# A change to a kernel

A Trainium2 kernel in Tile. Each change is traced through the code before it is run; then its result is given, and at the end why.

## The inputs

From the reference program:

~~~python
D_MODEL = 2048
BATCH = 1
SEQ = 512
DEPTH = 1
CHUNK = 64
N_META = 16
D_RWKV = 1024
RWKV_HEAD = 64
N_RWKV_HEADS = D_RWKV // RWKV_HEAD
D_DECAY_LORA = 64
D_AAA_LORA = 64
D_CONV = 1024
CONV_GROUP = 64
CONV_WIDTH = 3
RMS_EPS = 1e-6
LNX_EPS = 64e-5
RW_COLS = 4 * D_RWKV + D_DECAY_LORA + D_AAA_LORA
CV_COLS = 4 * D_CONV
IN_COLS = RW_COLS + CV_COLS
D_MIX = D_RWKV + D_CONV
kernel_name = "hymba_rwkv7_shortconv_block"
_drawn_inputs = setup_inputs
def setup_inputs(seed: int = 0) -> dict:
    key = jax.random.key(seed)
    ks = jax.random.split(key, 20)
    f32 = jnp.float32
    x = jax.random.normal(ks[0], (BATCH, SEQ, D_MODEL), f32)
    meta_tokens = jax.random.normal(ks[1], (N_META, D_MODEL), f32)
    norm_in_g = 1.0 + 0.05 * jax.random.normal(ks[2], (DEPTH, D_MODEL), f32)
    w_in = jax.random.normal(ks[3], (DEPTH, D_MODEL, IN_COLS), f32) * D_MODEL ** -0.5
    mu_shift = jax.random.uniform(ks[4], (DEPTH, RW_COLS), f32)
    w0 = jax.random.uniform(ks[5], (DEPTH, D_RWKV), f32, minval=-6.0, maxval=1.0)
    w_lora_up = jax.random.normal(ks[6], (DEPTH, D_DECAY_LORA, D_RWKV), f32) * D_DECAY_LORA ** -0.5
    a0 = 0.1 * jax.random.normal(ks[7], (DEPTH, D_RWKV), f32)
    a_lora_up = jax.random.normal(ks[8], (DEPTH, D_AAA_LORA, D_RWKV), f32) * D_AAA_LORA ** -0.5
    k_k = 0.85 + 0.05 * jax.random.normal(ks[9], (DEPTH, D_RWKV), f32)
    k_a = 1.0 + 0.05 * jax.random.normal(ks[10], (DEPTH, D_RWKV), f32)
    r_k = 0.1 * jax.random.normal(ks[11], (DEPTH, N_RWKV_HEADS, RWKV_HEAD), f32)
    lnx_g = 1.0 + 0.05 * jax.random.normal(ks[12], (DEPTH, D_RWKV), f32)
    lnx_b = 0.01 * jax.random.normal(ks[13], (DEPTH, D_RWKV), f32)
    conv_w = jax.random.normal(ks[14], (DEPTH, CONV_WIDTH, D_CONV), f32) * CONV_WIDTH ** -0.5
    w_out = jax.random.normal(ks[15], (DEPTH, D_MIX, D_MODEL), f32) * D_MIX ** -0.5
    norm_f_g = 1.0 + 0.05 * jax.random.normal(ks[16], (D_MODEL,), f32)
    return {"x": x, "meta_tokens": meta_tokens, "norm_in_g": norm_in_g, "w_in": w_in,
            "mu_shift": mu_shift, "w0": w0, "w_lora_up": w_lora_up, "a0": a0,
            "a_lora_up": a_lora_up, "k_k": k_k, "k_a": k_a, "r_k": r_k,
            "lnx_g": lnx_g, "lnx_b": lnx_b, "conv_w": conv_w, "w_out": w_out,
            "norm_f_g": norm_f_g}
def setup_inputs(seed=0):
    import zlib
    import numpy as np
    out = dict(_drawn_inputs(seed))
    spreads = {}
    factors = {'w_lora_up': 3.754,
     'a0': 5.063,
     'k_k': 12.272,
     'k_a': 3.761,
     'lnx_g': 3.981,
     'lnx_b': 28.445}
    for name, (base, spread) in spreads.items():
        noise = np.random.default_rng([zlib.crc32(name.encode()), seed]).standard_normal(out[name].shape)
        drawn = base * np.exp(spread * noise) if base else spread * noise
        out[name] = __import__('jax').numpy.asarray(drawn.astype(out[name].dtype))
    for name, factor in factors.items():
        out[name] = (out[name] * factor).astype(out[name].dtype)
    return out
~~~

## The kernel

This version passes the check below. Parts that the changes do not touch are left out, as marked.

~~~python
from contextlib import ExitStack, nullcontext
import numpy as np
import concourse.bass as bass
import concourse.tile as tile
from concourse import mybir
from concourse._compat import with_exitstack
F32 = mybir.dt.float32
F32R = mybir.dt.float32r
I32 = mybir.dt.int32
AF = mybir.ActivationFunctionType
ALU = mybir.AluOpType
AX = mybir.AxisListType
PSUM = bass.MemoryType.PSUM
DRAM = bass.MemoryType.DRAM
P = 128
DM = 2048
KT = DM // P
SEQ = 512
META = 16
L = SEQ + META
CH = 64
NCH = SEQ // CH + 1
LP = NCH * CH
NPAIR = 8
HW = 258
# ... lines 26 to 31 left out
V_N = 129
BLK = CH * 16 + 16
OPW = 9 * CH
O_AR, O_KK, O_BR, O_X, O_V, O_B, O_K = 0, 128, 256, 320, 384, 448, 512
# ... lines 36 to 48 stand in the diff
    c[:, C_ID : C_ID + P] = np.eye(P)
    s = np.arange(CH)[:, None]
    t = np.arange(CH)[None, :]
    strict = (s < t).astype(np.float32)
# ... lines 53 to 64 left out
    q = s // 16
    z16 = ((q % 2 == 0) & (t // 16 == q + 1)).astype(np.int32)
    m[:CH] = m[CH:] = z16
    return c, m
# ... lines 69 to 97 stand in the diff
    wp = ctx.enter_context(tc.tile_pool(name="wp", bufs=3))
    pvt = cp.tile([P, V_N], F32, name="pvt")
    cs = cp.tile([P, C_N], F32, name="cs")
    ms = cp.tile([P, CH], I32, name="ms")
    mhalf = cp.tile([P, 8], F32, name="mhalf")
    nc.gpsimd.memset(mhalf, -0.5)
    ident = cs[:, C_ID : C_ID + P]
    gmask = cs[:, C_GM : C_GM + 256].rearrange("p (h c) -> p h c", h=2)
    opd = [dp.tile([NCH * P * OPW], F32, tag=f"opd{j}", name=f"opd{j}", bufs=1) for j in range(NPAIR)]
    rbd = [dp.tile([P, SEQ], F32, tag=f"rbd{j}", name=f"rbd{j}", bufs=1) for j in range(NPAIR)]
# ... lines 108 to 137 stand in the diff
        return w_in[m, :, 1024 * k : 1024 * k + 1024]
    halves, form_of = [], {}
    for item in plan:
        form_of[item] = len(halves)
        what, i = item[0], item[1] if len(item) > 1 else 0
        if what in tile_of:
# ... lines 144 to 164 stand in the diff
        hi = wp.tile([P, 512], F32R, tag="hi", name=f"wh{q}", bufs=6)
        lo = wp.tile([P, 512], F32R, tag="lo", name=f"wl{q}", bufs=6)
        nc.scalar.copy(hi, rq)
# ... lines 168 to 187 stand in the diff
        if kind == "load":
            t = started[item] = take_slot(f"wr{item}")
# ... lines 190 to 222 stand in the diff
            j = state["next"]
            for job in [job for job in jobs if job[1] <= j]:
                start(job)
            slot = None
            if isinstance(halves[j], tuple):
                raw, slot = summed(halves[j])
            else:
                if j >= 8 and j < N_IN:
                    raw = slot = started.pop(j)
                else:
                    raw = chain.get(j - N_IN) if j >= N_IN else None
                    if raw is None:
                        raw = slot = take_slot(f"wr{j}", 3)
                    state["dma"] = nc.sync.dma_start(raw, halves[j]).ins
# ... lines 237 to 247 stand in the diff
    ph1 = ExitStack()
    xp = ph1.enter_context(tc.tile_pool(name="xp", bufs=1))
    xh = xp.tile([P, KT, L], F32R, name="xh")
    xl = xp.tile([P, KT, L], F32R, name="xl")
    rs = xp.tile([P, L], F32, name="rs")
    la = cq.tile([P, 2, L], F32R, name="la")
# ... lines 254 to 256 left out
    hl = cp.tile([P, 2, 8], F32, name="hl")
    smask = cq.tile([P, NCH, CH], F32, name="smask")
    pm = ph1.enter_context(tc.tile_pool(name="pm", bufs=4, space=PSUM))
    pz = ph1.enter_context(tc.tile_pool(name="pz", bufs=2, space=PSUM))
    pi = ph1.enter_context(tc.tile_pool(name="pi", bufs=1, space=PSUM))
    scr_x = [dp.tile([SCR], F32, tag=f"sx{b}", name=f"sx{b}", bufs=1) for b in range(2)]
    tp = ph1.enter_context(tc.tile_pool(name="tp", bufs=1))
    ph3 = ExitStack()
    fp = ph3.enter_context(tc.tile_pool(name="fp", bufs=1))
    fh = fp.tile([P, KT // 2, HW], F32R, name="fh")
    fl = fp.tile([P, KT // 2, HW], F32R, name="fl")
    def tr(name, dt=F32):
        return cq.tile([P, LP], dt, tag="tr", name=name, bufs=5)
    def tm(name):
        return tp.tile([P, LP], F32, tag="tm", name=name, bufs=3)
    def side_tile(name):
        return tp.tile([P, 2 * HW], F32, tag="cw", name=name, bufs=2)
    warm = tp.tile([P, 1], F32, name="warm")
    nc.gpsimd.memset(warm, 0.0)
    cold = tp.tile([P, 512], F32, tag="tm", name="cold", bufs=3)
    nc.vector.memset(cold, 0.0)
    pwarm = pi.tile([P, 512], F32, tag="ser", name="pwarm")
    for _ in range(2):
        nc.tensor.matmul(pwarm, cold[:, 0:P], cold, start=True, stop=True)
    accd = cq.tile([P, L], F32, tag="k", name="accd")
    raw = {}
# ... lines 283 to 301 left out
    def square_x(kt, first=False):
# ... lines 303 to 326 left out
    raw[0], raw[1] = fr[0][:, KT + P : F0], fr[2][:, 4 * P : F1]
# ... lines 328 to 401 left out
    def steps(ps, ranges, k4, q, ks=range(4), rs_=range(2)):
        hi, lo = quarters[q]
        for r, (a, b) in enumerate(ranges):
            if r not in rs_:
                continue
            for k in ks:
                kt = 4 * k4 + k
                w = slice(k * P, (k + 1) * P)
                for n, (ww, xx) in enumerate(((hi, xh), (hi, xl), (lo, xh))):
                    nc.tensor.matmul(
                        ps[r], ww[:, w], xx[:, kt, a:b], start=(kt == 0 and n == 0), stop=(kt == KT - 1 and n == 2)
                    )
                    yield (b - a) * 0.43
    def banks(ranges, name, pool, tag):
        return [pool.tile([P, b - a], F32, tag=tag, name=f"ps_{name}_{r}") for r, (a, b) in enumerate(ranges)]
    def main(f, ranges, name):
        prefetch(f + 4)
        ps = banks(ranges, name, pm, "main")
        for k4 in range(4):
            if k4 == 1:
                prefetch(f + 5)
            yield from steps(ps, ranges, k4, 2 * f + k4)
        return ps
    ROWS = {k: slice(8 * k, 8 * k + 8) for k in range(2)}
# ... lines 426 to 433 stand in the diff
        f = form_of[item]
        prefetch(f + 4)
        xs = [x[:, :, 2 * s : HW] for x in LEFTS[prod]]
        for q in range(2):
            hi, lo = quarters[2 * f + q]
            for k in range(4):
                kt, w = 4 * q + k, slice(k * P, (k + 1) * P)
                for n, (ww, x) in enumerate(((hi, xs[0]), (hi, xs[1]), (lo, xs[0]))):
                    nc.tensor.matmul(
                        bank, ww[:, w], x[:, kt], start=(kt == 0 and n == 0), stop=(kt == 7 and n == 2)
                    )
                    yield (HW - 2 * s) * 0.43
    def settle(h, g, op, temp, name):
        for n in range(4):
            ks = slice(2 * n, 2 * n + 2)
            t = two(temp(f"{name}{n}"), 0)[:, :, 0 : h.shape[2]]
            op(t, ks)
            nc.scalar.copy(h[:, ks], t)
            nc.vector.tensor_tensor(out=g[:, ks], in0=t, in1=h[:, ks].bitcast(F32), op=ALU.subtract)
    def two(t, s):
# ... lines 454 to 589 stand in the diff
            nc.vector.tensor_tensor(out=dst[:, a - base : b - base], in0=p, in1=rs[:, a:b], op=ALU.mult)
    def shift_full(ps, m, name, dst):
        pr = cq.tile([P, L + 1], F32, tag="pr", name=f"pr_{name}", bufs=2)
        nc.gpsimd.memset(pr[:, 0:1], 0.0)
        scaled(FULL, ps, pr, -1)
        sh = tm(f"sh_{name}")[:, 0:L]
        nc.scalar.activation(sh, pr[:, 0:L], AF.Copy, scale=col(V_MU, m))
# ... lines 597 to 600 left out
    def shift_real(ps, m, name, dst):
        pr = cq.tile([P, L + 1], F32, tag="pr", name=f"pr_{name}", bufs=2)
# ... lines 603 to 610 left out
    def gate(g, name, th=None):
        th = tm(f"th_{name}")[:, 0:SEQ] if th is None else th
        nc.scalar.activation(th, g, AF.Tanh, scale=0.5)
        nc.vector.scalar_tensor_tensor(out=g, in0=th, scalar=1.0, in1=g, op0=ALU.add, op1=ALU.mult)
# ... lines 615 to 626 left out
        return tc.issue_after(state.pop(what)) if what in state else nullcontext()
    def use(what, i, ps):
        if what == "lora":
            use_lora(ps)
        elif what in ("k", "v"):
# ... lines 632 to 635 left out
        elif what in ("r", "g"):
# ... lines 637 to 646 left out
        elif what == "h":
# ... lines 648 to 653 left out
            cv = side_tile(f"cv{i}")[:, 0:SEQ]
# ... lines 655 to 673 left out
        else:
            cv = got["h", i]
# ... lines 676 to 683 left out
    ready = set()
    direct = {}
# ... lines 686 to 708 left out
    def mains():
# ... lines 710 to 724 left out
        for k4 in range(1, 4):
            for n, (ps, rg) in enumerate(four):
# ... lines 727 to 731 left out
                if (k4, n) == (3, 3):
                    yield from steps(ps, rg, k4, 2 * h + k4 % 2, range(2))
# ... lines 734 to 736 left out
                    yield from steps(ps, rg, k4, 2 * h + k4 % 2, range(2, 4))
                    continue
                for r in range(2 if n < 3 else 1):
                    if (k4, n, r) == (3, 2, 1):
                        token_scale(yb, 0)
                    yield from steps(ps, rg, k4, 2 * h + k4 % 2, range(4), (r,))
        use("r", 0, pc)
        use("B", 0, pd)
        for item in plan[4:]:
            what = item[0]
# ... lines 747 to 754 stand in the diff
            rg = FULL if what in ("k", "v") else REAL if what in ("B", "gc") else TAIL
            ps = yield from main(f, rg, f"{what}{i}")
# ... lines 757 to 764 stand in the diff
    def later(ns, fn):
        pending.append((clock[0] + ns, fn))
        pending.sort(key=lambda e: e[0])
    def run_pending(upto):
        while pending and pending[0][0] <= upto:
            fn = pending.pop(0)[1]
            with tc.issue_after(state["dma"]):
                fn()
    def step():
        t = next(flow, None)
        if t is None:
            run_pending(float("inf"))
        else:
            clock[0] += t
            run_pending(clock[0])
        return t
    def fill(ns):
        while ns > 0:
            seen = len(ready)
            t = step()
            if t is None:
                return
            ns -= t
# ... lines 788 to 793 stand in the diff
        t = tr(name)
        nc.gpsimd.memset(t[:, META:CH], pad)
        hi, lo = up
        for a, b in ((0, 272), (272, L)):
            z = pz.tile([P, b - a], F32, tag="tz", name=f"{name}_{a}")
            nc.tensor.matmul(z, hi[:, j], la[:, j, a:b], start=True, stop=False)
            nc.tensor.matmul(z, lo[:, j], la[:, j, a:b], start=False, stop=True)
            with tc.high_priority(offset=AHEAD):
                if a == 0:
                    nc.scalar.activation(t[:, 0:META], z[:, 0:META], AF.Tanh, bias=w0, scale=0.5)
                    nc.scalar.activation(t[:, CH : 5 * CH], z[:, META:272], AF.Tanh, bias=w0, scale=0.5)
                else:
                    nc.scalar.activation(t[:, 5 * CH : LP], z, AF.Tanh, bias=w0, scale=0.5)
# ... lines 807 to 812 left out
    def lora_up(i):
        raw = cq.tile([P, 2, P], F32, tag="lur", name=f"lur{i}")
# ... lines 815 to 820 left out
    def split(t, name, n):
        hi = tr(f"{name}_h", F32R)[:, 0:n]
        lo = tr(f"{name}_l", F32R)[:, 0:n]
        nc.scalar.copy(hi, t)
        nc.vector.tensor_tensor(out=lo, in0=t, in1=hi.bitcast(F32), op=ALU.subtract)
        return hi, lo
# ... lines 827 to 841 left out
    def prepare(i):
# ... lines 843 to 858 left out
        nc.scalar.activation(e2, cc, AF.Exp, scale=-ALPHA)
# ... lines 860 to 884 left out
        nc.scalar.activation(sq, k, AF.Square, scale=col(V_KK, i))
# ... lines 886 to 945 left out
        NB = 8 * NCH
# ... lines 947 to 960 left out
        prod = tr(f"prod{i}")[0:NB, 0:512]
        tt = cq.tile([NB, 64], F32, tag="tt", name=f"tt{i}")
# ... lines 963 to 967 left out
        for m in (2, 4, 8):
            for b in range(16 // (2 * m)):
                o = b * 2 * m
                pq = prod[:, : m * m * m].rearrange("p (i j k) -> p i j k", i=m, j=m)
# ... lines 972 to 1023 left out
        return dict(gt=gt, xT=xT, xo=xo, i=i)
    def invert(two):
        first = two[0]["i"]
# ... lines 1027 to 1123 left out
    def recur(ch):
# ... lines 1125 to 1128 left out
        for c in range(NCH):
            last = c == NCH - 1
# ... lines 1131 to 1195 left out
            if not last:
                new = ch.tile([P, NPAIR, CH], F32, tag="st", name=f"st{c}", bufs=2)
                scale = dd[:, c].unsqueeze(2).to_broadcast([P, NPAIR, CH])
# ... lines 1199 to 1206 left out
    def norm(ch, zs, c):
# ... lines 1208 to 1210 left out
        def spread(j):
# ... lines 1212 to 1224 left out
        nc.vector.tensor_tensor(out=yc, in0=yc, in1=spread(3), op=ALU.mult)
        nc.vector.transpose(yt, yc.rearrange("p j s -> p (j s)"))
        def put():
            for b in range(4):
                nc.sync.dma_start(
                    bass.AP(
                        tensor=yd.tensor,
                        offset=yd.offset + (b // 2) * NPAIR * CH * SEQ + (c - 1) * CH + 32 * (b % 2),
                        ap=[[SEQ, 32], [32 * SEQ, 2 * NPAIR], [1, 32]],
                    ),
                    yt[32 * b : 32 * b + 32].rearrange("p (t s) -> p t s", s=32),
# ... lines 1236 to 1259 stand in the diff
    gp = pt.enter_context(tc.tile_pool(name="gp", bufs=1, side="right", reuse_waits="tile"))
    parts = {}
    HT = SEQ // 2
    T0, T1 = slice(0, HT), slice(HT, SEQ)
    def split_mix(j):
        n = HT if j < NPAIR else SEQ
        parts[j] = [pp.tile([P, n], F32R, name=f"m{a}{j}") for a in range(2)]
# ... lines 1267 to 1274 stand in the diff
                o = ((1 - h if place[j] == NPAIR - 1 else h) * NPAIR + place[j]) * CH
                nc.sync.dma_start(raw[hs], yd[o : o + CH])
            for x, w, z, o in ((raw, 0, rb, ALU.mult), (raw, 1, gg, ALU.add)):
                nc.vector.scalar_tensor_tensor(
                    out=raw, in0=x, scalar=hl[:, w, j : j + 1], in1=z, op0=o, op1=(ALU.add, ALU.mult)[w]
                )
        elif j not in direct:
            nc.sync.dma_start(raw, mixd[j])
        nc.scalar.copy(mh, raw[:, 0:n])
        nc.vector.tensor_tensor(out=ml, in0=raw[:, 0:n], in1=mh.bitcast(F32), op=ALU.subtract)
    forms = {"S3": (0, T1), "S5": (0, T0), "S1": (2, T1), "S4": (2, T0)}
    def quarter(k, tk, q):
        return mix[2 * k + q][:, :, tk]
    def sums(q):
        a11, a21, a12, a22 = quarter(0, T0, q), quarter(0, T1, q), quarter(1, T0, q), quarter(1, T1, q)
        nc.vector.tensor_tensor(out=a22, in0=a22, in1=a21, op=ALU.subtract)
# ... lines 1291 to 1320 stand in the diff
    po = ctx.enter_context(tc.tile_pool(name="po", bufs=8, space=PSUM, reuse_waits="tile"))
    ssq = pw.tile([P, 4, 5], F32, name="ssq")
    fv = pw.tile([P, 4, 3], F32, name="fv")
    sform = {
        (f, q): [pw.tile([P, 4, HT], F32R, tag=f"{f}{q}{a}", name=f"{f}{q}{a}") for a in range(2)]
        for q in range(2) for f in forms
    }
    xa = [pw.tile([P, 1024], F32, name=f"xa{t}") for t in range(4)]
    def split_form(f, q):
        k, tk = forms[f]
        x = mix[k + q][:, :, tk]
        hi, lo = sform[f, q]
        nc.scalar.copy(hi, x)
        nc.vector.tensor_tensor(out=lo, in0=x, in1=hi.bitcast(F32), op=ALU.subtract)
    LEFT = {"M1": 0, "M2": T0, "M7": "S3", "Q6": "S5", "P5": "S1", "P4": T1, "M3": "S4"}
    units = []
    for half in range(2):
        units += [(half, "M1", g) for g in range(4)]
        units += [(half, prod, g) for g in range(4) for prod in ("P5", "M7", "M3", "Q6")]
        ends = ("P4", 0), ("P4", 1), ("M2", 0), ("P4", 2), ("M2", 1), ("P4", 3), ("M2", 2), ("M2", 3)
        units += [(half, prod, g) for prod, g in sorted(ends, key=lambda e: half and e[0] == "M2")]
    U = {unit: u for u, unit in enumerate(units)}
    right, straight = {}, {}
    def left(prod, jj, part, s):
        w = LEFT[prod]
        tk = slice(s * P, (s + 1) * P)
        if isinstance(w, str):
            return sform[w, jj // 4][part][:, jj % 4, tk]
        if w == 0:
            return parts[jj][part][:, tk]
        return parts[NPAIR + jj][part][:, w][:, tk]
# ... lines 1352 to 1358 stand in the diff
        t = wp.tile([P, 1024], F32, tag=f"raw{state['wo'] % 3}", name=f"wo{half}{k}{col}{g}", bufs=1)
        state["wo"] += 1
        state["dma"] = nc.sync.dma_start(t, rows_of(half, k, col, g)).ins
        straight[half, k, col, g] = t
    def add_by_transfer(half, k, col, g):
        nc.gpsimd.dma_start(chain[g], rows_of(half, k, col, g), accum_op=ALU.add)
    def add(t, *block):
        x, y = straight[block], t()
        nc.vector.tensor_tensor(out=y, in0=y, in1=x, op=ALU.add)
    def split_unit(unit, t, home=None):
        for q in range(2):
            rq = t()[:, q * 512 : (q + 1) * 512]
            if home is None:
# ... lines 1372 to 1383 left out
    def squares(t, n, part=None):
# ... lines 1385 to 1392 left out
        half, prod, g = unit
# ... lines 1394 to 1402 left out
    def close(half, prod, z):
        n = 2 * half
        if prod == "M1":
            shared[:] = [pw.tile([P, 512], F32, tag=f"sh{s}", name=f"sh{half}{s}") for s in range(2)]
        for s in range(2):
            d, p, t = shared[s], z[s], 2 + s
            if prod == "M1":
                nc.scalar.copy(d, p)
                onto(s, n, p, ALU.add)
            elif prod == "P5":
                onto(t, n + 1, p, ALU.subtract)
                onto(s, n + 1, p, ALU.subtract)
            elif prod == "M7":
                onto(t, n + 1, p, ALU.subtract)
                onto(t, n, p, ALU.add)
            elif prod == "M3":
                onto(s, n + 1, p, ALU.subtract)
            elif prod == "Q6":
                nc.vector.tensor_tensor(out=d, in0=d, in1=p, op=ALU.add)
                for r, c, op in ((t, n, ALU.add), (t, n + 1, ALU.subtract), (s, n + 1, ALU.subtract)):
                    onto(r, c, d, op)
                squares(t, n + 1)
                squares(s, n + 1)
            elif prod == "P4":
                onto(t, n, p, ALU.add)
                squares(t, n)
            else:
                onto(s, n, p, ALU.add)
                squares(s, n)
# ... lines 1432 to 1437 left out
    def load_xb(m):
        xb.append(pp.tile([P, 4, 512], F32, tag=f"R{2 + m}", name=f"xb{m}"))
        c = 1024 + 512 * m
        behind(xb[m], xtok[:, c : c + 512].rearrange("(t p) c -> p t c", p=P))
    def load_gain():
        gfs.append(pp.tile([P, 4, 512], F32, tag="R0", name="gfb").rearrange("p a b -> p (a b)"))
# ... lines 1444 to 1447 left out
    def load_home(g):
        request(1, 1, 0, g)
        f = ("S1", "S3", "S4", "S5")[g]
        tiles = [
            pw.tile([P, 4, HT], F32R, tag=f"{f}0{a}", name=f"home{g}{a}").rearrange("p a b -> p (a b)") for a in range(2)
        ]
        split_unit(
            (1, "M2", g), passing(1, 1, 0, g),
# ... lines 1456 to 1459 left out
    def chained(g):
        return lambda: chain[g]
    for half in range(2):
        o = 28 * half
# ... lines 1464 to 1472 stand in the diff
                at(o + g - 2, split_unit, (1, "M1", g), chained(g))
            at(max(o + g, b - 5), add_by_transfer, half, 0, 1, g)
            at(b - (6 if g else 5), request, half, 0, 1, g)
            at(b - (4 if g else 5), request, half, 1, 1, g)
            at(b - 2, split_unit, (half, "P5", g), chained(g))
            at(b - 1, add, passing(half, 0, 1, g), half, 1, 1, g)
            at(b - 1, split_unit, (half, "M7", g), passing(half, 0, 1, g))
            at(b, split_unit, (half, "M3", g), passing(half, 1, 1, g))
# ... lines 1481 to 1508 left out
        half, prod, g = unit
# ... lines 1510 to 1549 left out
        nc.scalar.activation(here(t, 0), here(t, 0), AF.Copy, scale=r)
# ... lines 1551 to 1555 left out
    with tc.manual_schedule(engines={mybir.EngineType.DVE, mybir.EngineType.Activation, mybir.EngineType.Pool}):
        end = po.tile([P, 512], F32, tag="o", name="end")
# ... lines 1558 to 1572 left out
        for part in range(2):
            cols = slice(256 * part, 256 * part + 256)
            for jj in range(8):
                hi, lo = right[(1, "M2", jj // 2), jj % 2]
                for n, (m, w) in enumerate(((0, hi), (0, lo), (1, hi))):
                    nc.tensor.matmul(
                        ends[part], left("M2", jj, m, 1), w[:, cols], start=(jj == 0 and n == 0), stop=(jj == 7 and n == 2)
                    )
            h = here(1, 2)[:, cols]
            nc.vector.tensor_tensor(out=h, in0=h, in1=ends[part], op=ALU.add)
            squares(1, 2, part)
            gain(1, 2, nc.vector, cols)
            if part == 0:
                finish(0, (2, 0, 3))
# ... lines 1587 to 1593 stand in the diff
    hres = np.concatenate([np.asarray(i["meta_tokens"]), x], 0)
    xt = hres.reshape(L, KT, P).transpose(2, 1, 0)
    w = np.asarray(i["w_in"])[0].reshape(KT, P, 65, P).transpose(2, 1, 0, 3).reshape(65, P, DM)
    w, xv, xo = np.array(w), slice(16, 32), slice(0, NPAIR)
    w[xv] = w[xv].reshape(16, P, KT, 2, CH)[:, :, :, ::-1].reshape(16, P, DM)
    wo = np.array(np.asarray(i["w_out"])[0].reshape(KT, 2, CH, 4, 512))
# ... lines 1600 to 1603 left out
    def swapped(a, first, last):
        a = np.array(cols(a))
        a[:, first:last] = np.roll(a[:, first:last], CH, 0)
        return a
    cw = np.asarray(i["conv_w"])[0]
# ... lines 1609 to 1618 left out
    first = [w[m, :, 0:512].reshape(P, 4, P) for m in (32, 8, 0, 33)]
# ... lines 1620 to 1626 left out
def kernel(**inputs):
# ... lines 1628 to 1631 left out
    for name, a in _layout(inputs).items():
        a = np.ascontiguousarray(a)
        arrays[f"in_{name}_dram"] = a
        args.append(
            nc.dram_tensor(f"in_{name}_dram", a.shape, mybir.dt.from_np(a.dtype), kind="ExternalInput").ap()
        )
    args.append(nc.dram_tensor("out_0_dram", (SEQ, DM), F32, kind="ExternalOutput").ap())
# ... lines 1639 to 1642 left out
~~~

## The check

Each version is built for the chip and then run in the instruction-level simulator with its race detector on. The run must end, and the outputs must be finite and agree with the reference within bounds. A version can fail by a data race, a semaphore race, a deadlock, NaN or inf, wrong values, a read of memory that it has not written, or a refusal by the build. The simulator fills memory that was never written with NaN and refuses most reads of bytes that still belong to an earlier tile. Tile gives a tile its slot at its first write; tiles of one tag take their slots in the order in which the code first writes them, while other ready work may be reordered; a deadlock over slots is found when the kernel is built.

## Change 1, to the kernel above

~~~diff
--- before.py
+++ after.py
@@ -36,13 +36,16 @@
 SCR = NCH * 8 * BLK + 64
 FW = dict(
     evac=34, start=1062, lora=2200, gram=8000, gram_b=13500, gram2=5500, misc=2000, v=2000, vt=1000, solve=24500, solve_first=30000,
-    tr=3200, lev=3000, cp=4200, out=1500, begin=19500, p=2900, u=2900, s=5200, last=3700, mix=2600,
+    tr=3200, lev=3000, cp=4200, out=1500, begin=19500, p=4300, u=4300, s=7800, last=3700, mix=2600,
 )
 AHEAD, WEIGHTS = 6000, 3000
-DIRECT, BRIDGE, FIRST = (0, 1, 2, 3, 4), 5, (6, 7)
 SPREAD = (
-    "v0 k1 r1 v1 g0 g1 k2 r2 v2 k3 r3 v3 160 g2 260 760 g3 460 161 C0 261 761 k4 461 r4 v4 k5 r5 v5 "
-    "170 g4 270 770 g5 470 k6 171 r6 271 v6 771 k7 471 r7 v7 750 g6 751 g7"
+    "v0 k1 r1 v1 F6 g0 g1 k2 110 r2 210 610 v2 410 111 k3 211 611 r3 411 v3 120 "
+    "220 g2 620 k4 420 121 221 r4 621 k5 421 130 230 v4 630 r5 430 131 v5 231 631 g3 "
+    "431 140 g4 240 640 k6 440 r6 141 241 k7 641 v6 441 150 250 r7 650 v7 450 151 g5 "
+    "251 651 g6 451 g7 F5 C0 510 511 520 h0 521 530 531 540 gc0 541 550 551 S3 C6 710 "
+    "711 720 721 h6 730 731 740 B6 741 750 751 F3 gc6 310 311 320 C7 321 330 331 340 h7 "
+    "341 350 351 B7 gc7"
 )
 def _constants():
     c = np.zeros((P, C_N), np.float32)
@@ -69,29 +72,6 @@
 @with_exitstack
 def hymba_kernel(ctx: ExitStack, tc: tile.TileContext, xt, xtok, front, w_in, w_out, pv, lup, cst, msk, gf, out):
     nc = tc.nc
-    MEM={}
-    class W:
-        def __init__(s_,p,name,bufs): s_.p,s_.n,s_.b=p,name,bufs
-        def __enter__(s_): s_.q=s_.p.__enter__(); return s_
-        def __exit__(s_,*a):
-            return s_.p.__exit__(*a)
-        def tile(s_,shape,dt,tag=None,name=None,bufs=None,**k):
-            import math
-            z=4*math.prod(shape[1:])
-            kk=tag or name
-            d=MEM.setdefault(s_.n,{})
-            d[kk]=max(d.get(kk,0),z*(bufs or s_.b))
-            a=dict(k)
-            if tag: a['tag']=tag
-            if name: a['name']=name
-            if bufs: a['bufs']=bufs
-            return s_.q.tile(shape,dt,**a)
-    otp=tc.tile_pool
-    def ntp(name=None,bufs=1,**k):
-        p=otp(name=name,bufs=bufs,**k)
-        if 'space' in k: return p
-        return W(p,name,bufs)
-    tc.tile_pool=ntp
     ctx.enter_context(tc.manual_schedule(engines={mybir.EngineType.PE}))
     cp = ctx.enter_context(tc.tile_pool(name="cp", bufs=1))
     dp = ctx.enter_context(tc.tile_pool(name="dp", bufs=2, space=DRAM))
@@ -108,30 +88,23 @@
     gated = [dp.tile([P, SEQ], F32, tag=f"gated{j}", name=f"gated{j}", bufs=1) for j in range(NPAIR)]
     yd = dp.tile([2 * NPAIR * CH, SEQ], F32, tag="yd", name="yd", bufs=1)
     partd = {
-        (i, s, n): dp.tile([P, 2, HW - 2 * s], F32, tag=f"part{i}{s}{n}", name=f"part{i}{s}{n}", bufs=1)
-        for i in FIRST for s in range(2) for n in range(2)
+        (i, s): dp.tile([P, 4, HW - 2 * s], F32, tag=f"part{i}{s}", name=f"part{i}{s}", bufs=1)
+        for i in range(NPAIR) for s in range(2)
     }
     b0d = dp.tile([P, SEQ], F32, tag="b0d", name="b0d", bufs=1)
-    sevenths = [dp.tile([P, HW - 2 * s], F32, tag=f"sev{s}", name=f"sev{s}", bufs=1) for s in range(2)]
     mixd = {j: dp.tile([P, SEQ], F32, tag=f"mixd{j}", name=f"mixd{j}", bufs=1) for j in range(NPAIR, KT)}
     def col(off, i=0):
         return pvt[:, off + i : off + i + 1]
     def rsqrt(y, v):
         nc.gpsimd.tensor_tensor(out=y, in0=v, in1=mhalf[:, 0 : v.shape[1]], op=ALU.pow)
     plan = [("lora", 0), ("k", 0), ("r", 0), ("B", 0)]
-    spread = SPREAD
-    for word in spread.split():
-        what, i, s = word[:-1], word[-2], int(word[-1])
-        if word[0] in "1247":
-            plan.append((f"M{word[0]}", int(i), s))
+    for word in SPREAD.split():
+        if word[0].isdigit():
+            plan.append((f"M{word[0]}", int(word[1]), int(word[2])))
+        elif word[0] in "FS":
+            plan.append((word,))
         else:
-            plan.append((what, s))
-    plan += [(what, i) for i in DIRECT for what in ("C", "h", "B", "gc") if i or what in ("h", "gc")]
-    plan.append(("F5",))
-    for prod, form in (("M1", "F6"), ("M2", "F3"), ("M4", None)):
-        plan += [(prod, BRIDGE, s) for s in range(2)] + ([(form,)] if form else [])
-    for i in (BRIDGE,) + FIRST:
-        plan += [(prod, i, s) for prod in ("M5", "M6", "M3") for s in range(2)]
+            plan.append((word[:-1], int(word[-1])))
     tile_of = {"r": 0, "k": 8, "v": 16, "g": 24, "lora": 32, "B": 33, "C": 41, "h": 49, "gc": 57}
     def half_of(i, s, ab, k):
         m = tile_of[(("C", "h"), ("B", "gc"))[s][ab]] + i
@@ -144,21 +117,20 @@
             m = tile_of[what] + i
             halves += [w_in[m, :, 0:1024], w_in[m, :, 1024:2048]]
         elif what[0] == "M":
-            halves.append({"M1": half_of(*item[1:], 0, 0), "M2": half_of(*item[1:], 0, 1)}.get(what, item))
+            halves.append({"M1": half_of(*item[1:], 0, 0), "M2": half_of(*item[1:], 0, 1), "M3": half_of(*item[1:], 1, 1)}.get(what, item))
     halves[0:8] = [halves[j] for j in (0, 2, 4, 6, 1, 3, 5, 7)]
     N_IN = len(halves)
     halves += [w_out[0, g] for g in range(3)]
-    jobs = [(j - 1, j, "load", j) for j in range(8, N_IN) if not isinstance(halves[j], tuple)]
+    jobs = [(j - 2, j, "load", j) for j in range(8, N_IN) if not isinstance(halves[j], tuple)]
+    free_at = 0
     for item, f in form_of.items():
-        if item[0] == "M7":
-            jobs.append((f - 3 if item[1] != BRIDGE else f - 1, f, "sum", item))
-        elif item[0] == "M4" and item[1] == BRIDGE:
-            jobs.append((f - 8, f, "sum", item))
-        elif item[0] == "M5":
+        if item[0] == "M6":
+            jobs.append((max(free_at, f - 12), f, "sum", item))
+        elif item[0] == "M4":
+            free_at = f + 2
+        elif item[0] in ("M5", "M7"):
             jobs.append((f - 6, f, "sum", item))
-        elif item[0] == "M6":
-            jobs.append((f - 2, f, "spare", item))
-    jobs.sort()
+    jobs.sort(key=lambda e: e[1])
     quarters, chain, low = {}, {}, {}
     state = {"next": 0, "wo": 0}
     def split_w(q, rq, eng):
@@ -168,20 +140,17 @@
         low[q] = eng.tensor_tensor(out=lo, in0=rq, in1=hi.bitcast(F32), op=ALU.subtract).ins
         quarters[q] = (hi, lo)
     running, spare, started, slot_of = {}, {}, {}, {}
-    free = [0, 1, 2]
+    free = [(n, 0) for n in range(3)]
     def take_slot(name, kinds=5):
-        n = next(n for n in free if n < kinds)
+        n = next(e for e in free if e[0] < kinds)
         free.remove(n)
+        n = n[0]
         if n < 3:
             t = wp.tile([P, 1024], F32, tag=f"raw{n}", name=name, bufs=1)
         else:
             t = state["post"].tile([P, 1024], F32, tag=f"X{n}", name=name, bufs=1)
         slot_of[id(t)] = n
         return t
-    def ready_for(job):
-        if job[2] == "sum" and job[3][0] == "M7":
-            return True
-        return free and (job[2] == "load" or "post" in state)
     def start(job):
         jobs.remove(job)
         kind, item = job[2:]
@@ -190,33 +159,24 @@
             state["dma"] = nc.sync.dma_start(t, halves[item]).ins
             return
         prod, i, s = item
-        if kind == "spare":
-            t = spare[i, s] = take_slot(f"wr{i}{s}")
-            state["dma"] = nc.sync.dma_start(t, half_of(i, s, 1, 1)).ins
-            return
-        if prod == "M7":
+        if prod == "M6":
             t = fp.tile([P, 1024], F32, tag="Y", name=f"y{i}{s}", bufs=1)
-            parts_ = [(1, 0), (1, 1)]
+            parts_ = [(0, 0), (1, 0), (1, 1)]
         else:
             t = take_slot(f"x{prod}{i}{s}")
-            parts_ = [(1, 0), (1, 1), (0, 0), (0, 1)] if prod == "M4" else [(0, 0), (1, 0)]
+            parts_ = [(1, 0), (0, 0) if prod == "M5" else (1, 1)]
         state["dma"] = nc.sync.dma_start(t, half_of(i, s, *parts_[0])).ins
         for p in parts_[1:]:
             nc.gpsimd.dma_start(t, half_of(i, s, *p), accum_op=ALU.add)
-        running[prod, i, s] = t
+        running[item] = t
     def summed(item):
         prod, i, s = item
-        if prod == "M3":
-            t = spare.pop((i, s))
-            return t, t
-        key = {"M6": "M5", "M4": "M7"}.get(prod, prod)
-        t = running[prod if (prod, i) == ("M4", BRIDGE) else key, i, s]
-        if prod == "M6":
-            nc.gpsimd.tensor_tensor(out=t, in0=t, in1=spare[i, s], op=ALU.add)
-        elif prod == "M4" and i != BRIDGE:
-            for k in range(2):
-                nc.gpsimd.dma_start(t, half_of(i, s, 0, k), accum_op=ALU.add)
-        return t, t if prod == "M6" or (prod, i) == ("M4", BRIDGE) else None
+        t = running.pop(item)
+        return t, None if prod in ("M6", "M4") else t
+    def follow(item, t):
+        if item[0] == "M6":
+            nc.gpsimd.dma_start(t, half_of(item[1], item[2], 0, 1), accum_op=ALU.add)
+            running["M4", item[1], item[2]] = t
     def prefetch(upto):
         end = len(halves) if chain else N_IN
         while state["next"] < min(upto, end):
@@ -237,11 +197,22 @@
             with tc.high_priority(offset=WEIGHTS):
                 for q in range(2):
                     split_w(2 * j + q, raw[:, q * 512 : (q + 1) * 512], nc.gpsimd if q and 10 < j < N_IN else nc.vector)
+            if isinstance(halves[j], tuple):
+                follow(halves[j], raw)
             if slot is not None:
-                free.append(slot_of.pop(id(slot)))
+                free.append((slot_of.pop(id(slot)), j + 1))
             state["next"] = j + 1
-        while jobs and jobs[0][0] <= state["next"] and ready_for(jobs[0]):
-            start(jobs[0])
+        seen = False
+        for job in list(jobs):
+            if job[0] > state["next"] or job[1] > state["next"] + 16:
+                break
+            chained_ = job[3][0] == "M6" if job[2] == "sum" else False
+            if chained_:
+                start(job)
+            elif not seen and any(at_ < state["next"] for n, at_ in free):
+                start(job)
+            else:
+                seen = True
     keep = ctx.enter_context(tc.tile_pool(name="keep", bufs=1, side="right"))
     ph2 = ExitStack()
     cq = ph2.enter_context(tc.tile_pool(name="cq", bufs=1, side="right", reuse_waits="tile"))
@@ -426,8 +397,8 @@
     def plain(k, a):
         return xh[:, ROWS[k], a : a + HW], xl[:, ROWS[k], a : a + HW]
     LEFTS = {
-        "M1": plain(0, 14), "M2": plain(1, 14), "M7": (fh, fl), "M4": plain(1, 270),
-        "M5": plain(0, 270), "M6": plain(0, 12), "M3": plain(1, 12),
+        "M1": plain(0, 14), "M2": plain(1, 14), "M4": plain(1, 270),
+        "M6": (fh, fl), "M5": (fh, fl), "M7": (fh, fl), "M3": (fh, fl),
     }
     def product_of(item, bank):
         prod, i, s = item
@@ -454,136 +425,97 @@
         return t[:, 0 : 2 * (HW - 2 * s)].rearrange("p (a c) -> p a c", a=2)
     def tt(out, a, b, op):
         nc.vector.tensor_tensor(out=out, in0=a.bitcast(F32), in1=b.bitcast(F32), op=op)
-    def difference(x, y):
+    def combined(first, *others):
         def op(t, ks):
-            (xh_, xl_), (yh, yl) = ((v[0][:, ks], v[1][:, ks]) for v in (x, y))
-            tt(t, xh_, yh, ALU.subtract)
-            tt(t, t, xl_, ALU.add)
-            tt(t, t, yl, ALU.subtract)
+            at_ = first[0][:, ks]
+            for n, (sign, x) in enumerate(others):
+                for part in range(2):
+                    tt(t, at_, x[part][:, ks], ALU.add if sign > 0 else ALU.subtract)
+                    at_ = t
+            tt(t, t, first[1][:, ks], ALU.add)
         return op
-    def minus_sum(x, y, end=None):
-        def op(t, ks):
-            c = slice(0, HW - 2 if end is not None else HW)
-            e = slice(HW - 2, HW)
-            for n in range(2):
-                tt(t[:, :, c], t[:, :, c] if n else y[0][:, ks, c], x[n][:, ks, c], ALU.add)
-                if end is not None:
-                    tt(t[:, :, e], t[:, :, e] if n else y[0][:, ks, e], end[:, n, ks], ALU.add)
-            nc.vector.scalar_tensor_tensor(
-                out=t, in0=t, scalar=-1.0, in1=y[1][:, ks].bitcast(F32), op0=ALU.mult, op1=ALU.subtract
-            )
-        return op
-    def form7():
-        settle(fh, fl, difference(plain(0, 14), plain(0, 270)), tm, "f7")
-    def form5():
-        here_, there_ = ([x[:, :, 2:] for x in plain(k, 270)] for k in range(2))
-        settle(*here_, difference(there_, here_), side_tile, "f5")
-    def form6():
-        here_, there_ = ([x[:, :, 0:2] for x in plain(k, 270)] for k in range(2))
-        for n, x in enumerate(here_):
-            nc.vector.tensor_copy(edge[:, n], x.bitcast(F32))
-        t = edge[:, 2]
-        difference(there_, here_)(t, slice(0, KT // 2))
-        nc.scalar.copy(here_[0], t)
-        nc.vector.tensor_tensor(out=here_[1], in0=t, in1=here_[0].bitcast(F32), op=ALU.subtract)
-        settle(*plain(0, 12), minus_sum(plain(0, 14), plain(0, 270), edge), side_tile, "f6")
-    def form3():
-        settle(*plain(1, 12), minus_sum(plain(1, 14), plain(0, 12)), side_tile, "f3")
+    X00, X01, X10, X11 = plain(0, 14), plain(0, 270), plain(1, 14), plain(1, 270)
+    FORMS = {
+        "F6": (X01, (-1, X11), (-1, X00)), "F5": (X11, (-1, X01)), "S3": (X00, (-1, X01)),
+        "F3": ((fh, fl), (1, X11), (-1, X10)),
+    }
+    def form(name):
+        settle(fh, fl, combined(*FORMS[name]), tm if name == "F6" else side_tile, name)
     held = {}
     def add_to(d, a, b, op=ALU.add):
         nc.vector.tensor_tensor(out=d, in0=a, in1=b, op=op)
-    def fetch(i, which):
-        for s, n in which:
-            t = tm(f"c{i}{n}") if s == 0 else state["post"].tile([P, SEQ], F32, tag="pq", name=f"d{i}{n}", bufs=3)
-            held[i, s, n] = two(t, s)
-            if i == BRIDGE:
-                if n:
-                    nc.sync.dma_start(held[i, s, n][:, 0], sevenths[s])
-            else:
-                nc.sync.dma_start(held[i, s, n], partd[i, s, n])
-    order = (BRIDGE,) + FIRST
+    couples = [i for (w, i, s_) in [q for q in plan if q[0] == "M3"] if s_ == 0]
+    def fetch(i):
+        for s in range(2):
+            for n in range(2):
+                t = state["post"].tile([P, SEQ + 4], F32, tag="pq", name=f"d{i}{s}{n}", bufs=6)
+                held[i, s, n] = two(t, s)
+                nc.sync.dma_start(held[i, s, n], partd[i, s][:, 2 * n : 2 * n + 2])
     def take(item):
         prod, i, s = item
         bank = pm.tile([P, HW - 2 * s], F32, tag="main", name=f"{prod}{i}{s}")
-        if i == BRIDGE and prod == "M1" and s == 0:
-            fetch(i, ((0, 0), (0, 1), (1, 0), (1, 1)))
-        if prod == "M6" and s == 0 and i != order[-1]:
-            fetch(order[order.index(i) + 1], ((0, 0), (1, 0)))
-        if prod == "M5" and s == 1 and i != BRIDGE:
-            fetch(i, ((0, 1), (1, 1)))
+        n = HW - 2 * s
+        if prod == "M3" and s == 0:
+            if i == couples[0]:
+                fetch(i)
         yield from product_of(item, bank)
-        if prod in ("M1", "M2", "M7", "M4"):
-            if i == BRIDGE:
-                bridge(prod, s, bank)
+        d = partd[i, s]
+        if prod in ("M1", "M2", "M6", "M4"):
+            if prod == "M1":
+                held[i, s] = two(side_tile(f"q{i}{s}"), s)
+            t = held[i, s]
+            if prod == "M1":
+                nc.scalar.copy(t[:, 1], bank)
+            elif prod == "M2":
+                add_to(t[:, 0], t[:, 1], bank)
+                later(3500, lambda: nc.sync.dma_start(d[:, 0], t[:, 0]))
+            elif prod == "M6":
+                add_to(t[:, 1], t[:, 1], bank)
+                later(3500, lambda: nc.sync.dma_start(d[:, 2:4], t[:, 1].unsqueeze(1).to_broadcast([P, 2, n])))
             else:
-                first_part(prod, i, s, bank)
+                add_to(t[:, 0], t[:, 1], bank)
+                later(3500, lambda: nc.sync.dma_start(d[:, 1], t[:, 0]))
+                held.pop((i, s))
             return
-        if prod == "M5":
-            held[i, s] = bank
+        if prod in ("M5", "M7"):
+            if s == 0:
+                held[prod] = two(side_tile(f"{prod}{i}"), 0)
+            t = (held.pop(prod) if s else held[prod])[:, s, 0:n]
+            nc.scalar.copy(t, bank)
+            nc.gpsimd.dma_start(
+                d[:, 2:4] if prod == "M5" else d[:, 1:4:2], t.unsqueeze(1).to_broadcast([P, 2, n]), accum_op=ALU.add
+            )
             return
-        p, q = held[i, s, 0], held[i, s, 1]
-        if prod == "M6":
-            add_to(q[:, 1], q[:, 1], bank)
-            add_to(p[:, 1], p[:, 1], q[:, 1])
-            add_to(q[:, 1], q[:, 1], held.pop((i, s)))
-            nc.gpsimd.tensor_tensor(out=q[:, 0], in0=q[:, 0], in1=q[:, 1], op=ALU.add)
+        q = held[i, s, 1]
+        add_to(q[:, 0], q[:, 0], bank)
+        if s == 0:
+            conv(i)
+            if i != couples[-1]:
+                fetch(couples[couples.index(i) + 1])
         else:
-            add_to(q[:, 0], q[:, 0], bank)
-            conv(i) if s == 0 else finish_couple(i)
-    def first_part(prod, i, s, bank):
-        if prod == "M1":
-            held[i, s, 1] = two(side_tile(f"q{i}{s}"), s)
-            nc.scalar.copy(held[i, s, 1][:, 1], bank)
-        elif prod == "M2":
-            held[i, s, 0] = two(tm(f"p{i}{s}"), s)
-            add_to(held[i, s, 0][:, 0], bank, held[i, s, 1][:, 1])
-        else:
-            n = 0 if prod == "M4" else 1
-            t = held.pop((i, s, n))
-            nc.scalar.activation(t[:, 1 - n], bank, AF.Copy, scale=-1.0 if n else 1.0)
-            if n:
-                add_to(t[:, 1], t[:, 1], bank)
-            later(3500, lambda: nc.sync.dma_start(partd[i, s, n], t))
-    def bridge(prod, s, bank):
-        i = BRIDGE
-        if prod == "M7":
-            t = side_tile(f"q7{s}")[:, 0 : HW - 2 * s]
-            nc.scalar.activation(t, bank, AF.Copy, scale=-1.0)
-            later(3500, lambda: nc.sync.dma_start(sevenths[s], t))
-            ready.add(("M7", i, s))
-            return
-        p, q = held[i, s, 0], held[i, s, 1]
-        if prod == "M1":
-            nc.scalar.copy(p[:, 0], bank)
-            add_to(q[:, 1], bank, q[:, 0], ALU.subtract)
-        elif prod == "M2":
-            add_to(p[:, 0], p[:, 0], bank)
-        else:
-            nc.scalar.copy(p[:, 1], bank)
+            finish_couple(i)
     def conv(i):
         u, h = held.pop((i, 0, 0)), held.pop((i, 0, 1))
         nc.gpsimd.tensor_tensor(out=u, in0=u, in1=h, op=ALU.mult)
         add_to(u, u, nrs2, ALU.mult)
-        cv = side_tile(f"cv{i}")[:, 0:SEQ]
-        c2 = cv.rearrange("p (a c) -> p a c", a=2)
+        c2 = h[:, :, 0 : HW - 2]
         n = HW - 2
         nc.scalar.activation(c2, u[:, :, 0:n], AF.Copy, scale=col(V_CW, i))
         for j in (1, 2):
             nc.vector.scalar_tensor_tensor(
                 out=c2, in0=u[:, :, j : j + n], scalar=col(V_CW, 8 * j + i), in1=c2, op0=ALU.mult, op1=ALU.add
             )
-        held[i, "cv"] = cv
+        held[i, "cv"] = c2
     def finish_couple(i):
-        b, g = (held.pop((i, 1, n)).rearrange("p a c -> p (a c)") for n in range(2))
+        b, g = (held.pop((i, 1, n)) for n in range(2))
         cv = held.pop((i, "cv"))
-        nc.gpsimd.tensor_tensor(out=b, in0=b, in1=rs[:, META:L], op=ALU.mult)
-        nc.gpsimd.tensor_tensor(out=cv, in0=cv, in1=b, op=ALU.mult)
-        nc.vector.scalar_tensor_tensor(out=g, in0=g, scalar=-1.0, in1=rs[:, META:L], op0=ALU.mult, op1=ALU.mult)
-        gate(g, f"c{i}", side_tile(f"th_c{i}")[:, 0:SEQ])
-        o = direct.get(8 + i, cv)
-        nc.vector.scalar_tensor_tensor(out=o, in0=cv, scalar=0.5, in1=g, op0=ALU.mult, op1=ALU.mult)
-        if o is cv:
-            later(9000, lambda: nc.sync.dma_start(mixd[8 + i], cv))
+        scale = rs[:, META:L].rearrange("p (a c) -> p a c", a=2)
+        nc.gpsimd.tensor_tensor(out=b, in0=b, in1=scale, op=ALU.mult)
+        nc.gpsimd.tensor_tensor(out=b, in0=cv, in1=b, op=ALU.mult)
+        nc.vector.scalar_tensor_tensor(out=g, in0=g, scalar=-1.0, in1=scale, op0=ALU.mult, op1=ALU.mult)
+        gate(g, f"c{i}", two(side_tile(f"th_c{i}"), 1))
+        nc.vector.scalar_tensor_tensor(out=b, in0=b, scalar=0.5, in1=g, op0=ALU.mult, op1=ALU.mult)
+        later(9000, lambda: nc.sync.dma_start(mixd[8 + i], b.rearrange("p a c -> p (a c)")))
         ready.add(("gc", i))
     def scaled(ranges, ps, dst, base):
         for (a, b), p in zip(ranges, ps):
@@ -747,8 +679,8 @@
             if what[0] == "M":
                 yield from take(item)
                 continue
-            if what[0] == "F":
-                {"F5": form5, "F6": form6, "F3": form3}[what]()
+            if what in FORMS:
+                form(what)
                 continue
             i = item[1]
             f = form_of[item]
@@ -757,8 +689,6 @@
             if what == "B" and i < 4:
                 state["split"] = low[2 * f + 4]
             use(what, i, ps)
-            if item == ("g", 0):
-                form7()
     flow = mains()
     pending = []
     clock = [0.0]
@@ -788,6 +718,7 @@
             if len(ready) > seen:
                 ns += FW["evac"]
     def until(*key):
+        if key not in ready: print('  until',key,round(clock[0]))
         while key not in ready:
             step()
     def low_rank(i, j, up, w0, name, pad):
@@ -1236,24 +1167,34 @@
                 )
         later(10500, put)
     for i in range(0, NPAIR, 2):
-        invert([prepare(i), prepare(i + 1)])
+        print('P', i, round(clock[0]), sorted(ready)[-1:], len(ready))
+        a = prepare(i)
+        print('P', i+1, round(clock[0]), len(ready))
+        a = [a, prepare(i + 1)]
+        print('I', i, round(clock[0]), len(ready))
+        invert(a)
+    print('end', round(clock[0]))
     until("g", NPAIR - 1)
-    until("M7", BRIDGE, 1)
     run_pending(float("inf"))
-    ph3.close()
     ph2.close()
-    state["post"] = ph1.enter_context(tc.tile_pool(name="post", bufs=1))
-    free += [3, 4]
-    edge = state["post"].tile([P, 3, KT // 2, 2], F32, name="edge")
+    state["post"] = ph3.enter_context(tc.tile_pool(name="post", bufs=1))
+    free += [(3, 0), (4, 0)]
     nrs2 = state["post"].tile([P, 2, HW], F32, name="nrs2")
     for n in range(2):
         r = rs[:, 14 + 256 * n : 14 + 256 * n + HW]
         nc.vector.scalar_tensor_tensor(out=nrs2[:, n], in0=r, scalar=-1.0, in1=r, op0=ALU.mult, op1=ALU.mult)
     with tc.tile_pool(name="ch", bufs=1, side="right", reuse_waits="tile") as ch:
         recur(ch)
+    print('recur end', round(clock[0]))
+    until("gc", couples[-1])
+    run_pending(float("inf"))
+    state.pop("post")
+    assert {3, 4} <= {n for n, at_ in free}
+    free[:] = [e for e in free if e[0] < 3]
+    ph3.close()
     pp = ctx.enter_context(tc.tile_pool(name="pp", bufs=1, side="right", reuse_waits="tile"))
     mix = [pp.tile([P, 4, SEQ], F32, tag=f"R{m}", name=f"mix{m}") for m in range(4)]
-    for j in range(NPAIR, KT):
+    for j in range(NPAIR + 4, KT):
         if ("gc", j - NPAIR) not in ready:
             direct[j] = mix[j // 4][:, j % 4]
     pt = ExitStack()
@@ -1267,8 +1208,8 @@
         mh, ml = parts[j]
         raw = mix[j // 4][:, j % 4]
         if j < NPAIR:
-            rb = gp.tile([P, SEQ], F32, tag="rb", name=f"rb{j}", bufs=2)
-            gg = gp.tile([P, SEQ], F32, tag="gg", name=f"gg{j}", bufs=2)
+            rb = gp.tile([P, SEQ], F32, tag="rb", name=f"rb{j}", bufs=3)
+            gg = gp.tile([P, SEQ], F32, tag="gg", name=f"gg{j}", bufs=3)
             nc.sync.dma_start(rb, rbd[j])
             nc.sync.dma_start(gg, gated[j])
             for h, hs, ho in heads:
@@ -1291,30 +1232,29 @@
         nc.vector.tensor_tensor(out=a21, in0=a11, in1=a21, op=ALU.subtract)
         nc.vector.scalar_tensor_tensor(out=a11, in0=a22, scalar=-1.0, in1=a11, op0=ALU.mult, op1=ALU.subtract)
         nc.vector.scalar_tensor_tensor(out=a12, in0=a11, scalar=-1.0, in1=a12, op0=ALU.mult, op1=ALU.subtract)
-    for j in range(NPAIR, NPAIR + 3):
+    for j in range(NPAIR, NPAIR + 4):
         split_mix(j)
         fill(FW["last"])
     run_pending(float("inf"))
     for j in range(NPAIR):
         split_mix(j)
         fill(FW["mix"])
-        if j == 3:
-            until("gc", 3)
-            run_pending(float("inf"))
-            split_mix(NPAIR + 3)
+    print('mix', round(clock[0]))
     sums(0)
     pt.close()
     px = ctx.enter_context(tc.tile_pool(name="px", bufs=1, side="right", reuse_waits="tile"))
     def new_chain(half, g):
-        return (px if g < 2 else pw).tile([P, 1024], F32, tag=f"X{g}", name=f"x{half}{g}")
-    chain.update({g: new_chain(0, g) for g in range(2)})
+        return (px if g < 3 else pw).tile([P, 1024], F32, tag=f"X{g}", name=f"x{half}{g}")
+    chain.update({g: new_chain(0, g) for g in range(3)})
     for j in range(NPAIR + 4, KT):
         while ("gc", j - NPAIR) not in ready:
             step()
         run_pending(float("inf"))
         split_mix(j)
+    print('rest', round(clock[0]))
     for _ in flow:
-        pass
+        clock[0] += _
+    print('all', round(clock[0]))
     prefetch(len(halves))
     ph1.close()
     pw = ctx.enter_context(tc.tile_pool(name="pw", bufs=1, reuse_waits="tile"))
@@ -1352,7 +1292,7 @@
     def rows_of(half, k, col, g):
         return w_out[2 * half + col, 4 * k + g]
     def begin_chain(half, g):
-        if half or g >= 2:
+        if half or g == 3:
             chain[g] = new_chain(half, g)
         nc.sync.dma_start(chain[g], rows_of(half, 0, 0, g))
     def request(half, k, col, g):
@@ -1464,9 +1404,8 @@
         for g in range(4):
             b = o + 4 + 4 * g
             if half == 0:
-                if g >= 2:
+                if g == 3:
                     at(-1, begin_chain, 0, g)
-                if g == 3:
                     at(0, split_unit, (0, "M1", g), chained(g))
             else:
                 at(o + g - 4, begin_chain, 1, g)
@@ -1587,7 +1526,6 @@
                 nc.vector.tensor_tensor(out=fv[:, 1, 0:1], in0=fv[:, 1, 0:1], in1=ssq[:, 1, 3:4], op=ALU.add)
         row_scale(1, 4, nc.vector)
         finish_last(1)
-    for n,d in MEM.items(): print('MEM',n,sum(d.values()),d if n not in ('keep',) else '')
 def _layout(i):
     f = np.float32
     x = np.asarray(i["x"])[0]
~~~

### Trace

1. Hunks in order.
- FW gives more fill time; SPREAD is a new plan.
- The MEM wrapper goes.
- `partd[i, s]` becomes a DRAM tile [P, 4, HW-2s]; `sevenths` goes.
- Jobs, `free` pairs, `start`, `summed` and `follow` use tags raw0..2, X3, X4 and Y.
- LEFTS and FORMS: all combined left operands live in `fh`/`fl`.
- `fetch`, `take`, `conv`, `finish_couple` use tags pq (6 slots) and cw (2 slots), with accumulating DMAs into `partd`.
- `post` opens in `ph3` beside `fp`; an assert and `ph3.close()` follow the last couple.
- `gp` gets 3 bufs, `direct` starts at 12, `split_mix(11)` moves up, and chain 2 moves to `px`.

2. Plan coverage. SPREAD has v0-7, k1-7, r1-7, g0-7; C/h/gc for 0, 6, 7; B6, B7 (B0 is in the head). Products 1, 2, 6, 4, 5, 7, 3 each appear for i=1..5 with s=0,1. So `couples` = [1,2,3,4,5], and nothing is missing or doubled.

3. Algebra, with Wab,k and Xk,token-half. M1=W00·X00, M2=W01·X10, M6=(W00+W10+W11)(X01-X11-X00), M4=(all W)·X11, M5=(W00+W10)(X11-X01), M7=(W10+W11)(X00-X01), M3=W11(X00-X01+X11-X10).
- d0 = M1+M2, correct.
- d1 = M1+M6+M4+M7: W00 gets X01, W01 gets X11, W10 and W11 cancel.
- d2 = M1+M6+M5+M3 = -(W10·X00+W11·X10).
- d3 = M1+M6+M5+M7 = -(W10·X01+W11·X11).

The negative sign matches `scalar=-1.0` in `finish_couple` and the negative `nrs2` in `conv`. Slices agree: M5 adds to `d[:, 2:4]`, M7 to `d[:, 1:4:2]` (1 and 3), M3 to `q[:, 0]` (d2).

4. Do the forms hold the right value when used? F6 precedes 610, F5 stands before 510, S3 before 710, and F3 reads `(fh, fl)` while it is still S3, after 751. `settle` finishes t for two rows before overwriting those rows. `xh`/`xl` are no longer overwritten. Operands are [P,2,258] SBUF fp32 views, so they are legal.

5. Weight sums. M6 starts with (0,0), then adds (1,0) and (1,1) into Y. `follow` adds (0,1) after both split reads, under `running["M4",...]`, and M4 pops it. The next M6 start is held to `free_at = f + 2`, and the plan strictly alternates 6xx and 4xx. Y has a single owner at any time.

6. Can `take_slot` find nothing? Jobs are sorted by f, and the first refused non-chained one sets `seen`, so starts go in f order. If job j is unstarted when forced, no later slot job holds a slot. Head case: at next=6 job 8 takes one slot and at next=7 job 9 takes another; half 7 gets the third. The break on `job[0] > next` stops job 10. X3/X4 enter `free` only after `post` exists.

7. M2 delays its DMA of `t[:, 0]` by 3500 ns and M4 overwrites `t[:, 0]`. Could the store be recorded after the overwrite? One product is 24·258·0.43 ≈ 2660 ns. Between every 2is and 4is stand M6 and at least one main: 210 610 v2 410; 230 v4 630 r5 430; 251 651 g6 451. A main is 48 matmuls per range, over 512 or more columns in all, over 10000 ns. The clock passes 3500 before M4's evacuation, so the store comes first in program order and Tile makes the overwrite wait. Each generator has its own `t`, `d`, so late binding does no harm.

8. Order in DRAM. M6's base store into 2:4 and M4's into 1 are recorded at latest during g7, before F5, C0 and 510. M5 and M7 accumulate from Pool into the same bytes. The Trainium skill's DMA page warns that an accumulate beside another access loses writes unless a completion semaphore stands between; `partd` entries are Tile tiles, so Tile emits those waits. Destinations name each element once; only the source repeats, which that page permits. Accumulation is issued by GpSimd, as required.

9. cw, two slots. Early q tiles: q10 then q11, with q10's last store recorded before q20 is needed. M5 stage: 520 holds M52, h0's `cv0` takes the slot M51 left, 521 releases M52, then M53 and M54 reuse that slot. F3 temps cycle through one slot beside cv6; th_c4 and th_c5 do so beside cv7. Whether C0 also sits in cw is in left-out lines; nothing printed shows it there.

10. pq, six slots. fetch(1): four. After conv(1), u1 is free, so fetch(2) gets three at once; its fourth waits for `finish_couple(1)`, which needs product 311, whose weights `prefetch(f + 4)` already requested. At fetch(3), h2, b2, g2, b1 are live, leaving two slots. The third comes from b1's delayed store or from finish(2), the fourth from another of these. None of these releases depends on fetch(3), so no cycle. Size 516 holds both s=0 halves; s=1 uses 512, so `b.rearrange` is contiguous.

11. `conv` puts c2 over h: the Pool product reads h first, and the ACT write is a tracked WAR. `finish_couple` reads cv before the pq slot is released. Vector instructions with a bank take one PSUM input each; Pool touches only SBUF.

12. Does the flow reach 310 before `post` and `nrs2` exist? That needs ten M5, ten M7 and the directs 0 and 6 beyond g7. The prefix to g7 itself has grown by 24 products (about 64 µs), and few FW fills used before recur changed. The exact fill sum is in left-out lines.

13. The assert on {3,4}. `("gc", 5)` is added inside 351's evacuation, and the same `next(flow)` goes on into B7's `main`, whose `prefetch(f + 4)` reaches N_IN (B7 and gc7 are four halves). All input halves are then consumed and every slot returned. The assert holds, and no Y, pq or X tile is requested afterwards. `run_pending` flushes the stores before the close; nesting fp, post is last-in first-out.

14. Mix. gc0..gc3 are finished, so `split_mix(8..11)` reads written `mixd`. gc7 may be direct; that depends on the left-out `use`. Chain 0..2: `prefetch` loads and splits `w_out[0, g]` into `chain[g]`; only g=3 keeps `begin_chain` and the M1 split. Consistent.

15. Space. During recur, fp's 20608 bytes now sit beside a post of about 22640 (before: 16592, no fp), growth near 26.7 KB, with cq gone. The total needs unseen tiles. At mix the old post is gone while gp grows 4096, so that peak falls.

16. Weighing. No certain fault appears. The riskiest new access is M4's overwrite of `t[:, 0]` against the delayed store, closed by the main between each M2 and M4. Remaining risks are recur space and a cw slot cycle through unseen `use` lines. The forecast is a pass.

Verdict before the run: it passes the check (chance of passing: 75 in 100).

### Result

The version passed the check.

## Why change 1 passed

A near version deadlocked:

~~~text
DeadlockException: Deadlock detected!
Tile wo0111_12518 (needed by I-12519, InstDMACopy from kernel.py::1301) is waiting for a slot of tag 'raw0' of pool 'wp' (bufs=1); all of that tag's slots are held by wo0010_12410.
Tile th_c4_11985 (needed by I-11986, InstActivation from kernel.py::545) is waiting for a slot of tag 'cw' of pool 'tp' (bufs=2); all of that tag's slots are held by cv4_11684, cv7_11880.
Tile wo0012_12571 (needed by I-12572, InstDMACopy from kernel.py::1301) is waiting for a slot of tag 'raw1' of pool 'wp' (bufs=1); all of that tag's slots are held by wo0110_12412.
[cut]
~~~

From that version to this one:

~~~diff
--- before.py
+++ after.py
@@ -481,5 +481,5 @@
             if s == 0:
                 held[prod] = two(side_tile(f"{prod}{i}"), 0)
-            t = held[prod][:, s, 0:n]
+            t = (held.pop(prod) if s else held[prod])[:, s, 0:n]
             nc.scalar.copy(t, bank)
             nc.gpsimd.dma_start(
@@ -499,6 +499,5 @@
         nc.gpsimd.tensor_tensor(out=u, in0=u, in1=h, op=ALU.mult)
         add_to(u, u, nrs2, ALU.mult)
-        cv = side_tile(f"cv{i}")[:, 0:SEQ]
-        c2 = cv.rearrange("p (a c) -> p a c", a=2)
+        c2 = h[:, :, 0 : HW - 2]
         n = HW - 2
         nc.scalar.activation(c2, u[:, :, 0:n], AF.Copy, scale=col(V_CW, i))
@@ -507,14 +506,15 @@
                 out=c2, in0=u[:, :, j : j + n], scalar=col(V_CW, 8 * j + i), in1=c2, op0=ALU.mult, op1=ALU.add
             )
-        held[i, "cv"] = cv
+        held[i, "cv"] = c2
     def finish_couple(i):
-        b, g = (held.pop((i, 1, n)).rearrange("p a c -> p (a c)") for n in range(2))
+        b, g = (held.pop((i, 1, n)) for n in range(2))
         cv = held.pop((i, "cv"))
-        nc.gpsimd.tensor_tensor(out=b, in0=b, in1=rs[:, META:L], op=ALU.mult)
-        nc.gpsimd.tensor_tensor(out=cv, in0=cv, in1=b, op=ALU.mult)
-        nc.vector.scalar_tensor_tensor(out=g, in0=g, scalar=-1.0, in1=rs[:, META:L], op0=ALU.mult, op1=ALU.mult)
-        gate(g, f"c{i}", side_tile(f"th_c{i}")[:, 0:SEQ])
-        nc.vector.scalar_tensor_tensor(out=cv, in0=cv, scalar=0.5, in1=g, op0=ALU.mult, op1=ALU.mult)
-        later(9000, lambda: nc.sync.dma_start(mixd[8 + i], cv))
+        scale = rs[:, META:L].rearrange("p (a c) -> p a c", a=2)
+        nc.gpsimd.tensor_tensor(out=b, in0=b, in1=scale, op=ALU.mult)
+        nc.gpsimd.tensor_tensor(out=b, in0=cv, in1=b, op=ALU.mult)
+        nc.vector.scalar_tensor_tensor(out=g, in0=g, scalar=-1.0, in1=scale, op0=ALU.mult, op1=ALU.mult)
+        gate(g, f"c{i}", two(side_tile(f"th_c{i}"), 1))
+        nc.vector.scalar_tensor_tensor(out=b, in0=b, scalar=0.5, in1=g, op0=ALU.mult, op1=ALU.mult)
+        later(9000, lambda: nc.sync.dma_start(mixd[8 + i], b.rearrange("p a c -> p (a c)")))
         ready.add(("gc", i))
     def scaled(ranges, ps, dst, base):
~~~

The tightest place is tag `cw` of pool `tp`, with two slots. The plan reads `340 h7 341`: `conv(4)`, then the `cv = side_tile(f"cv{i}")[:, 0:SEQ]` of h7, then `finish_couple(4)`, which needs `th_c4`.

In the near version `conv` also took a side tile. When `th_c4` was due, cv4 and cv7 held both slots, exactly as the message says. cv4 was still to be read after the gate and stored to `mixd`; cv7 waits for gc7, which the plan puts after 341, 350, 351 and B7. Neither could leave first. The waits on `raw0` and `raw1` are likely work stalled behind this.

Here `c2 = h[:, :, 0 : HW - 2]` puts the convolution in h's own `pq` tile, dead once u·h is formed. The product goes into `b`, also in `pq`, and `b` is what is stored. So at 341 `cw` holds cv7 and `th_c4` only. The cost is that h keeps its `pq` slot until `finish_couple`; six slots allow it.

The kernel before the change also kept `cv` in `cw`. Its plan put every direct h before the couples 5, 6 and 7, so a couple's cv met only its own gate tile.

The rule comes from the code and the message: `bufs=2`, and a slot returns only after its tile's last access.

On a chip. No chip run of this version is shown, and a pass in the simulator leaves that open.

The trace in hindsight. The forecast was right. Step 9 decided it, with "th_c4 and th_c5 do so beside cv7"; it rests on c2 lying over h, stated in step 11, but does not say that a `cw` tile for cv would close the cycle.
Step 12 is false in "grown by 24 products (about 64 µs)": the old prefix up to g7 has 18 products, the new one 40, so 22 more, about 58 µs, while C0 left the prefix.
Step 16 ranked the M4 overwrite as riskiest; the near version broke in `cw`.
Steps 12 and 15 left the fill sum and the space total to left-out lines, and step 9 left C0's tag. The pass settles space, slot cycles and the start of the couples for the build and simulator.

To carry over. When a reordered plan interleaves two producers on one two-slot tag, list at each request the tiles still to be read and where their last reader stands. A tile held from `conv` to `finish_couple` across another item's long-lived tile leaves no slot for the gate.
